# A change to a kernel

A Trainium2 kernel in Tile. Each change is traced through the code before it is run; then its result is given, and at the end why.

## The inputs

From the reference program:

~~~python
D_MODEL = 1024
BATCH = 1
SEQ = 256
DEPTH = 2
N_A_LAYERS = DEPTH // 2
N_B_LAYERS = DEPTH - N_A_LAYERS
N_DENSE = (DEPTH + 1) // 2
N_MOE = DEPTH // 2
CONV_K = 31
N_HEADS = 16
HEAD_DIM = D_MODEL // N_HEADS
MOBA_BLOCK = 256
MOBA_TOPK = 3
Q_CHUNK = 32
D_FF = ((8 * D_MODEL // 3 + 255) // 256) * 256
N_EXPERTS = 8
TOP_K_EXPERTS = 2
D_FF_EXPERT = 7 * D_MODEL // 2
ALPHA = (2.0 * DEPTH) ** 0.25
BETA = (8.0 * DEPTH) ** -0.25
LN_EPS = 1e-5
NEG_INF = -1e30
ADA_INIT = 0.5
kernel_name = "yoco_conformer_moba_deepnorm_moe"
_drawn_inputs = setup_inputs
def setup_inputs(seed: int = 0) -> dict:
    key = jax.random.key(seed)
    ks = jax.random.split(key, 32)
    D = D_MODEL
    def nrm(k, shape, std):
        return jax.random.normal(k, shape, dtype=jnp.float32) * std
    return {
        "x": nrm(ks[0], (BATCH, SEQ, D), 1.0),
        "c": nrm(ks[1], (BATCH, D), 1.0),
        "ada_w": nrm(ks[2], (DEPTH, D, 6 * D), ADA_INIT * D ** -0.5),
        "ada_b": nrm(ks[3], (DEPTH, 6 * D), 0.01),
        "ln_g": 1.0 + nrm(ks[4], (DEPTH, 2, D), 0.05),
        "ln_b": nrm(ks[5], (DEPTH, 2, D), 0.01),
        "conv_in_w": nrm(ks[6], (N_A_LAYERS, D, 2 * D), D ** -0.5),
        "conv_in_b": nrm(ks[7], (N_A_LAYERS, 2 * D), 0.01),
        "conv_dw_w": nrm(ks[8], (N_A_LAYERS, CONV_K, D), CONV_K ** -0.5),
        "conv_dw_b": nrm(ks[9], (N_A_LAYERS, D), 0.01),
        "conv_norm_g": 1.0 + nrm(ks[10], (N_A_LAYERS, D), 0.05),
        "conv_norm_b": nrm(ks[11], (N_A_LAYERS, D), 0.01),
        "conv_out_w": nrm(ks[12], (N_A_LAYERS, D, D), BETA * D ** -0.5),
        "conv_out_b": nrm(ks[13], (N_A_LAYERS, D), 0.01),
        "kv_ada_w": nrm(ks[14], (D, 2 * D), ADA_INIT * D ** -0.5),
        "kv_ada_b": nrm(ks[15], (2 * D,), 0.01),
        "w_kv": nrm(ks[16], (D, 2 * D), D ** -0.5),
        "w_q": nrm(ks[17], (N_B_LAYERS, D, D), D ** -0.5),
        "w_o": nrm(ks[18], (N_B_LAYERS, D, D), BETA * D ** -0.5),
        "ffn_w13": nrm(ks[19], (N_DENSE, D, 2 * D_FF), D ** -0.5),
        "ffn_w2": nrm(ks[20], (N_DENSE, D_FF, D), BETA * D_FF ** -0.5),
        "router_w": nrm(ks[21], (N_MOE, D, N_EXPERTS), D ** -0.5),
        "router_b": nrm(ks[22], (N_MOE, N_EXPERTS), 0.01),
        "moe_w13": nrm(ks[23], (N_MOE, N_EXPERTS, D, 2 * D_FF_EXPERT), D ** -0.5),
        "moe_w2": nrm(ks[24], (N_MOE, N_EXPERTS, D_FF_EXPERT, D), BETA * D_FF_EXPERT ** -0.5),
    }
def setup_inputs(seed=0):
    import zlib
    import numpy as np
    out = dict(_drawn_inputs(seed))
    spreads = {}
    factors = {'ada_b': 3.382,
     'conv_in_b': 5.185,
     'conv_dw_b': 4.795,
     'conv_norm_g': 2.732,
     'conv_norm_b': 20.804,
     'conv_out_b': 3.24,
     'kv_ada_b': 5.922,
     'router_b': 3.058}
    for name, (base, spread) in spreads.items():
        noise = np.random.default_rng([zlib.crc32(name.encode()), seed]).standard_normal(out[name].shape)
        drawn = base * np.exp(spread * noise) if base else spread * noise
        out[name] = jnp.asarray(drawn.astype(out[name].dtype))
    for name, factor in factors.items():
        out[name] = (out[name] * factor).astype(out[name].dtype)
    return out
~~~

## The kernel

This version passes the check below. Parts that the changes do not touch are left out, as marked.

~~~python
import math
from contextlib import ExitStack
import numpy as np
import concourse.bass as bass
import concourse.tile as tile
from concourse import mybir
from concourse.masks import make_identity
from concourse._compat import with_exitstack
F32 = mybir.dt.float32
F32R = mybir.dt.float32r
I32 = mybir.dt.int32
U32 = mybir.dt.uint32
AF = mybir.ActivationFunctionType
ALU = mybir.AluOpType
AX = mybir.AxisListType
P = 128
D = 1024
KB = D // P
S = 256
NT = S // P
CK = 31
H = 16
DH = 64
FF = 2816
NE = 8
FE = 3584
CAP = 128
ALPHA = (2.0 * 2) ** 0.25
EPS = 1e-5
SLOPES = [2.0 ** (-8.0 * (h + 1) / H) for h in range(H)]
MASKED = 2.56e32
_INS = ["x", "c", "ada_w", "ada_b", "ln_g", "ln_b", "conv_in_w", "conv_in_b", "conv_dw_w", "conv_dw_b",
        "conv_norm_g", "conv_norm_b", "conv_out_w", "conv_out_b", "kv_ada_w", "kv_ada_b", "w_kv", "w_q",
        "w_o", "ffn_w13", "ffn_w2", "router_w", "router_b", "moe_w13", "moe_w2"]
CONV_VECTOR = (((0, 0, CK), (2, 0, CK)), ((4, 0, CK), (5, 18, CK)))
CONV_POOL = ((1, 0, CK), (3, 0, CK), (5, 0, 18))
CONV_TENSOR = (6, 7)
@with_exitstack
def build(ctx: ExitStack, tc: tile.TileContext, a: dict, dbg: dict | None = None):
    nc = tc.nc
    cpool = ctx.enter_context(tc.tile_pool(name="cpool", bufs=1))
    wraw = ctx.enter_context(tc.tile_pool(name="wraw", bufs=6))
    wsp = ctx.enter_context(tc.tile_pool(name="wsp", bufs=3))
    act = ctx.enter_context(tc.tile_pool(name="act", bufs=1))
    tmp = ctx.enter_context(tc.tile_pool(name="tmp", bufs=2))
    small = ctx.enter_context(tc.tile_pool(name="small", bufs=2))
    psum = ctx.enter_context(tc.tile_pool(name="psum", bufs=4, space=bass.MemoryType.PSUM))
    def dump(name, ap):
        if dbg is not None and name in dbg:
            nc.sync.dma_start(dbg[name], ap)
    def after(*ins):
        stack = ExitStack()
        for i in ins:
            stack.enter_context(tc.issue_after(i.ins))
        return stack
    def mmps(name):
        return psum.tile([P, 512], F32, tag="mm", name=name, bufs=3)
    def accps(name):
        return psum.tile([P, 512], F32, tag="acc", name=name)
    def sideps(name):
        return psum.tile([P, 512], F32, tag="side", name=name, bufs=1)
    crows = small.tile([KB, P], F32, tag="crows", name="crows", bufs=1)
    nc.sync.dma_start(crows[:], a["c"][0].rearrange("(k p) -> k p", p=P))
    dwrows = tmp.tile([124, 2, P], F32, tag="g32", name="dwrows")
    nc.scalar.dma_start(dwrows[:], a["conv_dw_w"][0].rearrange("j (k p) -> (j k) p", p=P)
                        .rearrange("(u r) p -> r u p", u=2))
    ident = cpool.tile([P, P], F32, name="ident")
    make_identity(nc, ident)
    ones = cpool.tile([P, P], F32, name="ones")
    nc.gpsimd.memset(ones[:], 1.0)
    ps = mmps("ps_c")
    nc.tensor.transpose(ps[:, :KB], crows[:], ident[:KB, :KB])
    cact = cpool.tile([P, KB], F32, name="cact")
    nc.scalar.activation(cact[:], ps[:, :KB], AF.Sigmoid)
    nc.vector.tensor_tensor(cact[:], cact[:], ps[:, :KB], op=ALU.mult)
    crep = cpool.tile([P, KB, 32], F32, name="crep")
    nc.vector.tensor_copy(crep[:], cact[:, :, None].to_broadcast([P, KB, 32]))
    rows = tmp.tile([104, P], F32, tag="h32", name="rows")
# ... lines 79 to 85 left out
    dwT = cpool.tile([P, CK * KB], F32, name="dwT")
    ps = mmps("ps_dw")
# ... lines 88 to 90 left out
    C_IN_B, C_DW_B, C_NG, C_NB, C_LNG, C_LNB = 0, 16, 24, 32, 40, 72
    xtm = act.tile([P, NT, D], F32, tag="xtm", name="xtm")
    def columns():
        cols = cpool.tile([P, 104], F32, name="cols")
        ps = mmps("ps_cols")
        nc.tensor.transpose(ps[:, :104], rows[:], ident[:104, :104])
        nc.vector.tensor_copy(cols[:], ps[:, :104])
        return cols
    spare = {"e2_0_256": ("cd", 4), "eu0_1024_0": ("cd", 4), "eu0_1024_1": ("xtm", 1)}
    def load(src, shape, name, parts=1):
        if name in spare:
            tag, bufs = spare.pop(name)
            t = act.tile([P] + list(shape), F32, tag=tag, name=name, bufs=bufs)
        else:
            t = wraw.tile([P] + list(shape), F32, tag="raw", name=name)
        n = shape[0] // parts
        for i in range(parts):
            last_load[:] = [nc.sync.dma_start(t[:, i * n:(i + 1) * n], src[:, i * n:(i + 1) * n])]
        return t
    last_load = []
    last_split, last_mm, last_norm, last_gt = [], [], [], []
    def split(raw, shape, name, spare=False, parts=1):
        if spare:
            hi, lo = [act.tile([P] + list(shape), F32R, tag="cd", name=f"{name}_{u}", bufs=4) for u in "hl"]
        else:
            hi = wsp.tile([P] + list(shape), F32R, tag="whi", name=name + "_h")
            lo = wsp.tile([P] + list(shape), F32R, tag="wlo", name=name + "_l")
        n = shape[0] // parts
        for i in range(parts):
            ks = slice(i * n, (i + 1) * n)
            ia = nc.scalar.activation(hi[:, ks], raw[:, ks], AF.Copy)
            iv = nc.vector.tensor_tensor(lo[:, ks], raw[:, ks], hi[:, ks].bitcast(F32), op=ALU.subtract)
        last_split[:] = [ia, iv]
        return hi, lo
    def wtile(src, shape, name, spare=False, parts=1):
        return split(load(src, shape, name, parts), shape, name, spare, parts)
    def mm3(out, l, r, start, stop):
        (lh, ll), (rh, rl) = l, r
        nc.tensor.matmul(out, lh, rh, start=start, stop=False)
        nc.tensor.matmul(out, ll, rh, start=False, stop=False)
        return nc.tensor.matmul(out, lh, rl, start=False, stop=stop)
    class Ada:
        def __init__(self, w, b, name):
            self.w, self.b, self.name, self.k, self.raw = w, b, name, [0, 0], {}
            self.ps = sideps(name + "_ps")
        def fetch(self, h, n=KB // 2):
            for q in range(self.k[h], min(KB // 2, self.k[h] + n)):
                if (h, q) not in self.raw:
                    self.raw[h, q] = load(self.w[q * 2 * P:(q + 1) * 2 * P, h * D:(h + 1) * D]
                                          .rearrange("(j p) n -> p j n", p=P), [2, D], f"{self.name}_w{h}{q}",
                                              2 if (self.name, h, q) == ("e00", 0, 3) else 1)
        def step(self, h, n=KB // 2):
            self.fetch(h, n)
            for q in range(self.k[h], min(KB // 2, self.k[h] + n)):
                raw = self.raw.pop((h, q))
                for j in range(2):
                    for g in range(4):
                        nc.tensor.matmul(self.ps[32 * g:32 * g + 32, h * 256:(h + 1) * 256], crep[:, 2 * q + j, :],
                                         raw[:, j, g * 256:(g + 1) * 256], start=(q == 0 and j == 0),
                                         stop=(q == KB // 2 - 1 and j == 1))
            self.k[h] = min(KB // 2, self.k[h] + n)
        def done(self, h):
            self.step(h)
            bias = tmp.tile([P, 256], F32, tag="adab", name=f"{self.name}_b{h}", bufs=2)
            nc.sync.dma_start(bias[:], self.b[h * D:(h + 1) * D].rearrange("(g n) -> g n", g=4)[:, None, :]
                              .to_broadcast([4, 32, 256]))
            e = small.tile([P, 256], F32, tag="adae", name=f"{self.name}_e{h}", bufs=2)
            nc.vector.tensor_tensor(e[:], self.ps[:, h * 256:(h + 1) * 256], bias[:], op=ALU.add)
            return e
    def ada_cols(e, name):
        c = small.tile([P, KB], F32, tag="adac", name=name + "_c", bufs=9)
        ps = mmps(name + "_tr")
        for m in range(2):
            nc.tensor.transpose(ps[:, m * P:(m + 1) * P], e[:, m * P:(m + 1) * P], ident[:])
        nc.vector.tensor_copy(c[:].rearrange("p (g m) -> p g m", g=4),
                              ps[:, :2 * P].rearrange("p (m g r) -> p g m r", m=2, g=4)[:, :, :, 0])
        return c
    def row_parts(e, name):
        for g in range(4):
            ps = mmps(f"{name}_ps{g}")
            gs = slice(32 * g, 32 * g + 1)
            nc.tensor.matmul(ps[:, :256], ones[gs, :], e[gs, :], start=True, stop=True)
            yield slice(g * 256, (g + 1) * 256), ps[:, :256]
    def gate_row(e, name):
        r = act.tile([P, D], F32, tag="grow", name=name, bufs=1)
        for sl, ps in row_parts(e, name):
            nc.scalar.activation(r[:, sl], ps, AF.Copy, bias=1.0)
        return r
    def row_bcast(src, name, tag="row", bufs=2):
        r = act.tile([P, D], F32, tag=tag, name=name, bufs=bufs)
        nc.sync.dma_start(r[:], src[None, :].to_broadcast([P, D]))
        return r
    def affine(sc, sh, ln, name):
        A = small.tile([P, KB], F32, tag="affA", name=name + "_A", bufs=4)
        B = small.tile([P, KB], F32, tag="affB", name=name + "_B", bufs=4)
# ... lines 186 to 195 left out
    def pair8(name, tag, shape=(KB, S)):
        n = {"ab": 2, "cd": 4}[tag]
        return [act.tile([P] + list(shape), F32R, tag=tag, name=f"{name}_{u}", bufs=n) for u in "hl"]
    def to_dmajor(src, name):
        pss = [accps(f"{name}_tr{q}") for q in range(KB // 2)]
        for t in range(NT):
            for q in range(KB // 2):
                for j in range(2):
                    k = 2 * q + j
                    tr = nc.tensor.transpose(pss[q][:, j * S + t * P:j * S + (t + 1) * P],
                                             src[:, t, k * P:(k + 1) * P], ident[:])
        last_mm[:] = [tr]
        return pss
    def modulate(pss, aff, name, tag):
        (A, B), (hh, hl) = aff, pair8(name, tag)
        for q, ps in enumerate(pss):
            h32 = tmp.tile([P, 2, S], F32, tag="h32", name=f"{name}_f{q}")
            ks = slice(2 * q, 2 * q + 2)
            for j in range(2):
                k = 2 * q + j
                la = nc.scalar.activation(h32[:, j, :], ps[:, j * S:(j + 1) * S], AF.Identity,
                                          scale=A[:, k:k + 1], bias=B[:, k:k + 1])
            nc.vector.tensor_copy(hh[:, ks, :], h32[:])
            lv = nc.vector.tensor_tensor(hl[:, ks, :], h32[:], hh[:, ks, :].bitcast(F32), op=ALU.subtract)
        return (hh, hl), (la, lv)
    def rstd_of(var, name, n=1, out=None):
        w = small.tile([P, 3, n], F32, tag=f"lnw{n}", name=name + "_w")
# ... lines 223 to 236 left out
    def post_ln(acc, G, XB, name):
        xhat = XB if acc is None else act.tile([P, NT, D], F32, tag="big0", name=name)
        for t in range(NT):
            st = small.tile([P, 2, 6], F32, tag="bnst", name=f"{name}_st{t}")
# ... lines 241 to 246 left out
            mv = small.tile([P, 2], F32, tag="bnmv", name=f"{name}_mv{t}")
# ... lines 248 to 252 left out
    def ln_rows(ln):
        l, i = divmod(ln, 2)
        return row_bcast(a["ln_g"][l, i], f"lng{ln}"), row_bcast(a["ln_b"][l, i], f"lnb{ln}")
    def next_xb(xhat, rows, name):
        xb = act.tile([P, NT, D], F32, tag="xtm", name=name)
        g, b = rows
        for t in range(NT):
            for n in range(2):
                ns = slice(n * 512, (n + 1) * 512)
                nc.vector.scalar_tensor_tensor(xb[:, t, ns], xhat[:, t, ns], ALPHA, g[:, ns], op0=ALU.mult,
                                               op1=ALU.mult)
        for t in range(NT):
            for n in range(2):
                ns = slice(n * 512, (n + 1) * 512)
                nc.vector.scalar_tensor_tensor(xb[:, t, ns], b[:, ns], ALPHA, xb[:, t, ns], op0=ALU.mult, op1=ALU.add)
        return xb
    def rows_tm(acc, tiles, nrows):
        for t in range(NT):
            ts = slice(t * P, (t + 1) * P)
            for n in range(2):
                cs = slice(n * 512, (n + 1) * 512)
                for r0, (gh, gl, b0), (wh, wl) in tiles:
                    for j in range(2):
                        last_mm[:] = [mm3(acc[t][n][:], (gh[:, b0 + j, ts], gl[:, b0 + j, ts]), (wh[:, j, cs], wl[:, j, cs]),
                            r0 + j * P == 0, r0 + j * P == nrows - P)]
    def row_tile(w, r0, name, spare=False):
        return wtile(w[r0:r0 + 2 * P, :].rearrange("(k p) n -> p k n", p=P), [2, D], f"{name}{r0}", spare)
    def proj_tm(hT, w, name, behind=()):
        acc = [[accps(f"{name}_a{t}{n}") for n in range(2)] for t in range(NT)]
        tiles = [(q * 2 * P, (hT[0], hT[1], 2 * q), w[q] if isinstance(w, list) else row_tile(w, q * 2 * P, name))
                 for q in range(KB // 2)]
        for i, part in enumerate((tiles[:1], tiles[1:2], tiles[2:])):
            with after(*behind[i:i + 1]):
                rows_tm(acc, part, D)
        return acc
    def coltile(w, c0, width, q, name, parts=1):
        n = 2048 // width
        return wtile(w[q * n * P:(q + 1) * n * P, c0:c0 + width].rearrange("(k p) n -> p k n", p=P), [n, width],
                     f"{name}_{q}", parts=parts)
    def colchunk(w, c0, width, name, lead=(), parts=1):
        return list(lead) + [coltile(w, c0, width, q, name, parts) for q in range(len(lead), KB * width // 2048)]
    def dmajor(ps, tiles, hT):
        k0 = 0
        for wh, wl in tiles:
            n = wh.shape[1]
            for f in range(2 * len(ps)):
                out = ps[f // 2][:, f % 2 * S:(f % 2 + 1) * S]
                fs = slice(f * P, (f + 1) * P)
                for k in range(n):
                    mm3(out, (wh[:, k, fs], wl[:, k, fs]), (hT[0][:, k0 + k, :], hT[1][:, k0 + k, :]),
                        k0 + k == 0 and f % 2 == 0, k0 + k == KB - 1 and f % 2 == 1)
            k0 += n
    aw, ab = a["ada_w"], a["ada_b"]
    def ada_group(l, g, name):
        return Ada(aw[l, :, g * 2048:(g + 1) * 2048], ab[l, g * 2048:(g + 1) * 2048], name)
    dgs = {}
    def tap_w(i, j):
        return dwT[:, j * KB + i:j * KB + i + 1]
    def conv_diag(i, u):
        dgs[i, u] = act.tile([P, 16, P], F32, tag="cd", name=f"dg{i}_{u}", bufs=4)
        for j in range(16 * u, min(CK, 16 * u + 16)):
            nc.scalar.activation(dgs[i, u][:, j % 16, :], ident[:], AF.Copy, scale=tap_w(i, j))
    for i, u in ((CONV_TENSOR[0], 0), (CONV_TENSOR[0], 1), (CONV_TENSOR[1], 0)):
# ... lines 316 to 324 left out
    A, B = affine(c00c[:], c00h[:], None, "aff0")
    hT, behind = modulate(xps, (A, B), "h0", "ab")
    U = act.tile([P, KB, S + CK - 1], F32, tag="big0", name="U")
    nc.gpsimd.memset(U[:, :, 0:CK - 1], 0.0)
    dw = act.tile([P, KB, S], F32, tag="cd", name="dw", bufs=4)
    win = a["conv_in_w"][0]
    def conv_vector(grp):
        dst, ps = {}, [accps(f"cvv{i}") for i, _, _ in grp]
        for u, (i, j0, j1) in enumerate(grp):
            dst[i] = dw[:, i, :] if j0 == 0 else tmp.tile([P, S], F32, tag="g32", name=f"cp{i}")[:]
# ... lines 335 to 345 left out
    def conv_pool(i, j0, j1):
        nc.scalar.activation(dw[:, i, :], U[:, i, j0:j0 + S], AF.Identity, scale=tap_w(i, j0),
                             bias=cols[:, C_DW_B + i:C_DW_B + i + 1])
        for b0 in range(j0 + 1, j1, 4):
            pr = tmp.tile([P, 4, S], F32, tag="gm", name=f"pr{i}_{b0}")
            for j in range(b0, min(j1, b0 + 4)):
                nc.scalar.activation(pr[:, j - b0, :], U[:, i, j:j + S], AF.Copy, scale=tap_w(i, j))
                nc.gpsimd.tensor_tensor(dw[:, i, :], dw[:, i, :], pr[:, j - b0, :], op=ALU.add)
    def conv_tensor(i):
        ps = mmps(f"cv{i}")
        for j in range(CK):
            nc.tensor.matmul(ps[:, :S], dgs[i, j // 16][:, j % 16, :], U[:, i, j:j + S], start=(j == 0),
                             stop=(j == CK - 1))
        nc.scalar.activation(dw[:, i, :], ps[:, :S], AF.Identity, bias=cols[:, C_DW_B + i:C_DW_B + i + 1])
    for ch in range(4):
        with after(*(() if ch == 0 else behind)):
            wg = colchunk(win, D + ch * 256, 256, f"cig{ch}", parts=1 if ch else 2)
        ps = mmps(f"cgp{ch}")
        sg = tmp.tile([P, 2, S], F32, tag="h32", name=f"sg{ch}")
# ... lines 365 to 371 left out
        ps = mmps(f"cap{ch}")
# ... lines 373 to 380 left out
    parts = {}
# ... lines 382 to 399 left out
    bst = small.tile([P, NT, KB // 2, 6], F32, tag="cnst", name="cn_st", bufs=1)
    for i, k0 in enumerate((0, 2, 4, 6)):
        ps = mmps(f"cn_tr{k0}")
# ... lines 403 to 407 left out
    mv = small.tile([P, NT, 2], F32, tag="cnmv", name="cn_mv", bufs=1)
    for t in range(NT):
        nc.vector.bn_aggr(mv[:, t, :], bst[:, t])
    rn = small.tile([P, 2, NT], F32, tag="cnrn", name="cn_rn", bufs=1)
    rc = rstd_of(mv[:, :, 1], "cn", n=NT)
    dgm = tmp.tile([P, 2 * NT, P], F32, tag="g32", name="cn_dg")
# ... lines 414 to 429 left out
    for q in range(KB // 2):
        ks = slice(2 * q, 2 * q + 2)
# ... lines 432 to 434 left out
        z32 = tmp.tile([P, 2, S], F32, tag="h32", name=f"z{q}")
# ... lines 436 to 447 left out
    lead = [coltile(w13, 0, 512, 0, "fa0")]
# ... lines 449 to 453 left out
    ekv = Ada(a["kv_ada_w"], a["kv_ada_b"], "ekv")
# ... lines 455 to 462 left out
    def ffn_up(c0, width, lead=()):
        nb = width // P
        gt = act.tile([P, 2, nb, S], F32R, tag="cd", name=f"gt{c0}", bufs=4)
# ... lines 466 to 470 left out
        for q, ps in enumerate(pss):
            ss.append(tmp.tile([P, 512], F32, tag="h32", name=f"s{c0}_{q}"))
# ... lines 473 to 476 left out
        for q, ps in enumerate(pss):
            g = tmp.tile([P, 512], F32, tag="g32", name=f"g{c0}_{q}")
            nc.vector.tensor_tensor(g[:], ss[q][:], ps[:], op=ALU.mult)
            ghq = gh[:, 2 * q:2 * q + 2, :].rearrange("p k s -> p (k s)")
            nc.scalar.activation(ghq, g[:], AF.Copy)
            nc.vector.tensor_tensor(gl[:, 2 * q:2 * q + 2, :].rearrange("p k s -> p (k s)"), g[:],
                                    ghq.bitcast(F32), op=ALU.subtract)
        return [(c0 + 2 * q * P, (gh, gl, 2 * q)) for q in range(nb // 2)]
    def ffn_down(parts):
        rows_tm(acc, [(r0, b0, row_tile(w2, r0, "f2_")) for r0, b0 in parts], FF)
    pend = []
    for i, c0 in enumerate(range(0, FF, 512)):
        if i == 0:
            with after(last[1]):
                nxt = ffn_up(c0, 512, lead)
            with after(last_split[1]):
                xb = next_xb(xh0, lnr, "xb1")
            lnr = ln_rows(1)
        else:
            nxt = ffn_up(c0, min(512, FF - c0))
        if i == 0:
            G02 = gate_row(G02e, "G02")
        if i < 2:
            ekv.step(i)
        if i == 2:
            ckvh, ckvc = [ada_cols(ekv.done(h), f"ckv{h}") for h in range(2)]
            e10 = ada_group(1, 0, "e10")
        if i in (3, 4):
            e10.step(i - 3)
        if i == 4:
            c10h, c10c = [ada_cols(e10.done(h), f"c10{h}") for h in range(2)]
            e11 = ada_group(1, 1, "e11")
        while len(pend) > 1:
            ffn_down([pend.pop(0)])
        pend += nxt
    while len(pend) > 2:
        ffn_down([pend.pop(0)])
    ffn_down(pend)
    wkv, wq, wo = a["w_kv"], a["w_q"][0], a["w_o"][0]
    lead = [coltile(wq, 0, 512, 0, "qk0q")]
    e11.fetch(0)
    e11.fetch(1)
    with after(*last_mm):
        e11.step(0)
    xh1 = post_ln(acc, G02, xb, "xh1")
    dump("xh1", xh1[:])
    aq, akv = affine(c10c[:], c10h[:], 1, "affq"), affine(ckvc[:], ckvh[:], 1, "affkv")
    pss = to_dmajor(xh1, "x2")
    with after(*last_mm):
        e11.step(1)
    hq, last = modulate(pss, aq, "hq", "cd")
    with after(*last):
        lead.append(coltile(wq, 0, 512, 1, "qk0q"))
    hkv, last = modulate(pss, akv, "hkv", "ab")
    qT = act.tile([P, KB, S], F32, tag="big0", name="qT")
    kT = act.tile([P, KB, S], F32, tag="cd", name="kT", bufs=4)
    V = act.tile([P, NT, D], F32, tag="cd", name="V", bufs=4)
# ... lines 534 to 549 left out
    SP = [(0, P), (P, P + S)]
    dist = act.tile([P, P + S], F32, tag="dist", name="dist")
# ... lines 552 to 557 left out
    def scores(hb, bank):
        sc = act.tile([P, 2, P + S], F32, tag="cd", name=f"sc{hb}", bufs=4)
        mx = small.tile([P, NT, 2], F32, tag="mx", name=f"mx{hb}")
        sm = small.tile([P, NT, 2], F32, tag="sm", name=f"sm{hb}")
        for u in range(2):
            us = slice(u * DH, (u + 1) * DH)
            pss = bank(f"pss{hb}_{u}")
            for t, (c0, c1) in enumerate(SP):
                nc.tensor.matmul(pss[:, c0:c1], qT[us, hb, t * P:(t + 1) * P], kT[us, hb, :c1 - c0],
                                 start=True, stop=True)
            nc.vector.scalar_tensor_tensor(sc[:, u, :], dist[:], -SLOPES[2 * hb + u], pss[:, :P + S],
                                           op0=ALU.mult, op1=ALU.add)
        for t, (c0, c1) in enumerate(SP):
            nc.vector.tensor_reduce(mx[:, t, :], sc[:, :, c0:c1], axis=AX.X, op=ALU.max, negate=True)
            for u in range(2):
                nc.scalar.activation(sc[:, u, c0:c1], sc[:, u, c0:c1], AF.Exp, bias=mx[:, t, u:u + 1],
                                     accum_out=sm[:, t, u:u + 1])
        nc.vector.reciprocal(sm[:], sm[:])
        for t, (c0, c1) in enumerate(SP):
            for u in range(2):
                nc.vector.tensor_scalar(sc[:, u, c0:c1], sc[:, u, c0:c1], sm[:, t, u:u + 1], None, op0=ALU.mult)
        return sc
    scs = {hb: scores(hb, mmps) for hb in range(2)}
    acc = proj_tm(hkv, wkv[:, D:2 * D], "vproj")
    e12 = ada_group(1, 2, "e12")
    c12c = ada_cols(e12.done(0), "c12c")
    for t in range(NT):
        for n in range(2):
            nc.scalar.activation(V[:, t, n * 512:(n + 1) * 512], acc[t][n][:], AF.Copy)
    oh, ol = pair8("o", "ab")
    pvs = []
    for hb in range(KB):
        sc = scs.pop(hb)
        pso = mmps(f"pso{hb}")
        PT = tmp.tile([P, 2, S + P], F32, tag="gm", name=f"PT{hb}")
        psT = [mmps(f"psT{hb}_{u}") for u in range(2)]
        for u in range(2):
            for t, (c0, c1) in enumerate(SP):
                for kt in range(t + 1):
                    d0 = t * P if kt == 0 else S
                    nc.tensor.transpose(psT[u][:, d0:d0 + P], sc[:, u, c0 + kt * P:c0 + (kt + 1) * P], ident[:])
            nc.scalar.activation(PT[:, u, :], psT[u][:, :S + P], AF.Copy)
        for u in range(2):
            us = slice(u * DH, (u + 1) * DH)
            vs = slice((2 * hb + u) * DH, (2 * hb + u + 1) * DH)
            nc.tensor.matmul(pso[us, 0:S], V[:, 0, vs], PT[:, u, 0:S], start=True, stop=False)
            pvs.append(nc.tensor.matmul(pso[us, P:S], V[:, 1, vs], PT[:, u, S:S + P], start=False, stop=True))
        nc.scalar.activation(oh[:, hb, :], pso[:, :S], AF.Copy)
        nc.vector.tensor_tensor(ol[:, hb, :], pso[:, :S], oh[:, hb, :].bitcast(F32), op=ALU.subtract)
        if hb + 2 < KB:
            scs[hb + 2] = scores(hb + 2, accps)
    acc = proj_tm((oh, ol), wo, "wo", [pvs[0], pvs[0], pvs[-1]])
    lead = [coltile(a["moe_w13"][0, 0], 0, 512, 0, "eu0_0")]
    sel = cpool.tile([P, NE], F32, name="sel")
# ... lines 612 to 614 left out
    rw = act.tile([P, KB, 32], F32, tag="dist", name="rw")
    nc.gpsimd.memset(rw[:], 0.0)
    nc.sync.dma_start(rw[:, :, :NE], a["router_w"][0].rearrange("(k p) e -> p k e", p=P))
    rb = act.tile([P, NE], F32, tag="rb", name="rb")
    nc.sync.dma_start(rb[:], a["router_b"][0][None, :].to_broadcast([P, NE]))
    ioe = small.tile([P, CAP], F32, tag="ioe", name="ioe", bufs=1)
    nc.gpsimd.iota(ioe[:], pattern=[[1, CAP]], base=0, channel_multiplier=0, allow_small_or_imprecise_dtypes=True)
    tri = cpool.tile([P, P], F32, name="tri")
    nc.gpsimd.affine_select(out=tri[:], in_=ones[:], pattern=[[1, P]], compare_op=ALU.is_gt, fill=0.0, base=0,
                            channel_multiplier=-1)
    xh2 = post_ln(acc, G11, xb, "xh2")
    dump("xh2", xh2[:])
    with after(*last_mm):
        e12.step(1)
    pss = to_dmajor(xh2, "x3")
    A, B = affine(c12c[:], c11h[:], 2, "aff3")
    psl = mmps("logits")
    for q, ps in enumerate(pss):
        h32 = tmp.tile([P, 2, S], F32, tag="h32", name=f"r_f{q}")
        for j in range(2):
            k = 2 * q + j
            if j == 0:
                la = nc.scalar.activation(h32[:, j, :], ps[:, j * S:(j + 1) * S], AF.Identity, scale=A[:, k:k + 1],
                                          bias=B[:, k:k + 1])
            else:
                lv = nc.vector.tensor_scalar(h32[:, j, :], ps[:, j * S:(j + 1) * S], A[:, k:k + 1], B[:, k:k + 1],
                                             op0=ALU.mult, op1=ALU.add)
            g = k % 4
            nc.tensor.matmul(psl[32 * g:32 * g + 32, :S], rw[:, k, :], h32[:, j, :], start=(k < 4), stop=(k >= 4))
    lgT = tmp.tile([P, S], F32, tag="g32", name="lgT")
    nc.scalar.activation(lgT[:], psl[:, :S], AF.Copy)
    psl = mmps("logits_t")
    for t in range(NT):
        nc.tensor.matmul(psl[:, t * NE:(t + 1) * NE], lgT[:, t * P:(t + 1) * P], sel[:], start=True, stop=True)
    xgh, xgl = pair8("xg", "ab", (NT, D))
    for t in range(NT):
        with after(*([la] if t else [])):
            nc.scalar.activation(xgh[:, t, :], xh2[:, t, :], AF.Copy)
            nc.gpsimd.tensor_tensor(xgl[:, t, :], xh2[:, t, :], xgh[:, t, :].bitcast(F32), op=ALU.subtract)
    lg = small.tile([P, NT, NE], F32, tag="lg", name="lg", bufs=1)
    nc.vector.tensor_tensor(lg[:], psl[:, :NT * NE].rearrange("p (t e) -> p t e", t=NT),
                            rb[:, None, :].to_broadcast([P, NT, NE]), op=ALU.add)
    dump("lg", lg[:])
    top = small.tile([P, NT, 8], F32, tag="top", name="top", bufs=1)
    tix = small.tile([P, NT, 8], U32, tag="tix", name="tix", bufs=1)
# ... lines 660 to 662 left out
    tif = small.tile([P, NT, 2], F32, tag="tif", name="tif", bufs=1)
    nc.vector.tensor_copy(tif[:], tix[:, :, 0:2])
    pick = small.tile([P, NT, 2, NE], F32, tag="pick", name="pick", bufs=1)
    nc.vector.tensor_tensor(pick[:], ioe[:, None, None, :NE].to_broadcast([P, NT, 2, NE]),
                            tif[:, :, :, None].to_broadcast([P, NT, 2, NE]), op=ALU.is_equal)
    M = small.tile([P, NT, NE], F32, tag="M", name="M", bufs=1)
    nc.vector.tensor_tensor(M[:], pick[:, :, 0, :], pick[:, :, 1, :], op=ALU.add)
    psp = mmps("pos")
# ... lines 671 to 673 left out
    m1 = small.tile([P, NT, NE], F32, tag="m1", name="m1", bufs=1)
    nc.vector.tensor_scalar(m1[:], M[:], -4096.0, 4096.0, op0=ALU.mult, op1=ALU.add)
    pos = small.tile([P, NT, NE], F32, tag="pos", name="pos", bufs=1)
    last_pos = nc.vector.tensor_tensor(pos[:], m1[:], psp[:, 0:2 * NE].rearrange("p (t e) -> p t e", t=NT), op=ALU.add)
    pos2 = small.tile([P, NT, NE], F32, tag="pos2", name="pos2", bufs=1)
    gates = small.tile([P, NT, NE], F32, tag="gates", name="gates", bufs=1)
    cmi = small.tile([P, 1], I32, tag="cmi", name="cmi", bufs=1)
    w01 = small.tile([P, 2, NT], F32, tag="w01", name="w01", bufs=1)
    nc.vector.tensor_tensor(w01[:, 1, :], top[:, :, 1], top[:, :, 0], op=ALU.subtract)
    nc.scalar.activation(w01[:, 1, :], w01[:, 1, :], AF.Exp)
    def route_rest():
        nc.vector.tensor_scalar(w01[:, 0, :], w01[:, 1, :], 1.0, None, op0=ALU.add)
        nc.vector.reciprocal(w01[:, 0, :], w01[:, 0, :])
        nc.vector.tensor_tensor(w01[:, 1, :], w01[:, 1, :], w01[:, 0, :], op=ALU.mult)
        for t in range(NT):
            nc.vector.tensor_scalar(gates[:, t, :], pick[:, t, 0, :], w01[:, 0, t:t + 1], None, op0=ALU.mult)
            nc.vector.scalar_tensor_tensor(gates[:, t, :], pick[:, t, 1, :], w01[:, 1, t:t + 1], gates[:, t, :],
                                           op0=ALU.mult, op1=ALU.add)
        nc.vector.tensor_scalar(pos2[:], pos[:], -float(CAP), None, op0=ALU.add)
        psn = mmps("cnt")
        nc.tensor.matmul(psn[:, 0:NE], ones[:], M[:, 0, :], start=True, stop=False)
        nc.tensor.matmul(psn[:, 0:NE], ones[:], M[:, 1, :], start=False, stop=True)
        cmax = small.tile([P, 1], F32, tag="cmax", name="cmax", bufs=1)
        nc.vector.tensor_reduce(cmax[:], psn[:, 0:NE], axis=AX.X, op=ALU.max)
        nc.vector.tensor_copy(cmi[:], cmax[:])
    class Gather:
        def __init__(self, e0, n, posx, name):
            self.n, self.name = n, name
            self.oneh = tmp.tile([P, NT, n, CAP], F32R, tag="oneh", name=name + "_P", bufs=1)
            for t in range(NT):
                for i in range(n):
                    self.last = nc.vector.tensor_scalar(self.oneh[:, t, i, :], ioe[:], posx[:, t, e0 + i:e0 + i + 1],
                                                        None, op0=ALU.is_equal)
            self.xe = [act.tile([P, 2, KB, CAP], F32R, tag="cd", name=f"{name}_x{i}", bufs=4) for i in range(n)]
            self.pt = [act.tile([P, S], F32R, tag="pt", name=f"{name}_pt{i}", bufs=4) for i in range(n)]
        def block(self, k, bank=mmps):
            n, w = self.n, self.n * CAP
            ps = bank(f"{self.name}_ps{k}")
            for t in range(NT):
                for u, src in enumerate((xgh, xgl)):
                    nc.tensor.matmul(ps[:, :w], src[:, t, k * P:(k + 1) * P],
                                     self.oneh[:, t].rearrange("p n c -> p (n c)"),
                                     start=(t == 0 and u == 0), stop=(t == NT - 1 and u == 1))
            x32 = tmp.tile([P, n, CAP], F32, tag="h32", name=f"{self.name}_f{k}")
            nc.scalar.activation(x32[:].rearrange("p n c -> p (n c)"), ps[:, :w], AF.Identity, scale=A[:, k:k + 1],
                                 bias=B[:, k:k + 1])
            for i in range(n):
                hi = self.xe[i][:, 0, k, :]
                nc.vector.tensor_copy(hi, x32[:, i, :])
                self.last = nc.vector.tensor_tensor(self.xe[i][:, 1, k, :], x32[:, i, :], hi.bitcast(F32),
                                                    op=ALU.subtract)
        def transposes(self):
            for i in range(self.n):
                ps = sideps(f"{self.name}_pt{i}")
                for t in range(NT):
                    nc.tensor.transpose(ps[:, t * P:(t + 1) * P], self.oneh[:, t, i, :].bitcast(F32), ident[:])
                nc.scalar.activation(self.pt[i][:], ps[:, :S], AF.Copy)
        def result(self):
            return [(x[:, 0], x[:, 1], p) for x, p in zip(self.xe, self.pt)]
    def exp_up(e, j, xe, lead=()):
        w = a["moe_w13"][0, e]
        ps = []
        for c0 in (j * 512, FE + j * 512):
            wt = colchunk(w, c0, 512, f"eu{e}_{c0}", lead)
            lead = ()
            ps.append(mmps(f"eup{e}_{c0}"))
            for k in range(KB):
                wh, wl = wt[k // 4]
                last_mm[:] = [mm3(ps[-1][:], (xe[0][:, k, :], xe[1][:, k, :]), (wh[:, k % 4, :], wl[:, k % 4, :]), k == 0,
                                   k == KB - 1)]
        pa, pb = ps
        s = tmp.tile([P, 512], F32, tag="h32", name=f"es{e}_{j}")
        g = tmp.tile([P, 512], F32, tag="g32", name=f"eg{e}_{j}")
        nc.scalar.activation(s[:], pa[:], AF.Silu)
        nc.vector.tensor_tensor(g[:], s[:], pb[:], op=ALU.mult)
        pt = sideps(f"ept{e}_{j}")
        for m in range(4):
            nc.tensor.transpose(pt[:, m * P:(m + 1) * P], g[:, m * P:(m + 1) * P], ident[:])
        gt = tmp.tile([P, 2, 4, CAP], F32R, tag="gm", name=f"egt{e}_{j}")
        gh, gl = gt[:, 0], gt[:, 1]
        ghf = gh.rearrange("p m c -> p (m c)")
        ia = nc.scalar.activation(ghf, pt[:], AF.Copy)
        iv = nc.vector.tensor_tensor(gl.rearrange("p m c -> p (m c)"), pt[:], ghf.bitcast(F32), op=ALU.subtract)
        last_gt[:] = [ia, iv]
        return e, j, gh, gl
    oacc = {}
    def exp_down(e, j, gh, gl):
        if j == 0:
            oacc[e] = [accps(f"eo{e}_{n}") for n in range(2)]
        o = oacc[e]
        w = a["moe_w2"][0, e]
        if e == NE - 1 and j == FE // 512 - 1:
            for n in range(2):
                src = w[j * 512:(j + 1) * 512, n * 512:(n + 1) * 512].rearrange("(k p) n -> p k n", p=P)
                parts = [(0, 4)] if n == 0 else [(0, 2), (2, 4)]
                name = f"e2_{e}_last{n}"
                raw = wraw.tile([P, 4, 512], F32, tag="raw", name=name)
                hi = wsp.tile([P, 4, 512], F32R, tag="whi", name=name + "_h")
                lo = wsp.tile([P, 4, 512], F32R, tag="wlo", name=name + "_l")
                for k0, k1 in parts:
                    nc.sync.dma_start(raw[:, k0:k1], src[:, k0:k1])
                for k0, k1 in parts:
                    with after(*last_gt[1 - n:]):
                        nc.scalar.activation(hi[:, k0:k1], raw[:, k0:k1], AF.Copy)
                        nc.vector.tensor_tensor(lo[:, k0:k1], raw[:, k0:k1], hi[:, k0:k1].bitcast(F32),
                                                op=ALU.subtract)
                for u, (x, y) in enumerate(((gh, hi), (gl, hi), (gh, lo))):
                    for m in range(4):
                        nc.tensor.matmul(o[n][:], x[:, m, :], y[:, m, :], start=False, stop=u == 2 and m == 3)
            return
        for q in range(2):
            r0 = j * 512 + q * 256
            wh, wl = wtile(w[r0:r0 + 256, :].rearrange("(k p) n -> p k n", p=P), [2, D], f"e2_{e}_{r0}")
            for jj in range(2):
                m = 2 * q + jj
                for n in range(2):
                    ns = slice(n * 512, (n + 1) * 512)
                    mm3(o[n][:], (gh[:, m, :], gl[:, m, :]), (wh[:, jj, ns], wl[:, jj, ns]),
                        j == 0 and m == 0, j == FE // 512 - 1 and m == 3)
    def weigh(e):
        o = oacc.pop(e)
        om = act.tile([P, 2, 2, 512], F32R, tag="big0", name=f"om{e}")
        for n in range(2):
            ns = slice(n * 512, (n + 1) * 512)
            og = tmp.tile([P, 512], F32, tag="g32", name=f"og{e}_{n}")
            nc.vector.tensor_tensor(og[:], o[n][:], G12[:, ns], op=ALU.mult)
            nc.scalar.activation(om[:, n, 0, :], og[:], AF.Copy)
            nc.vector.tensor_tensor(om[:, n, 1, :], og[:], om[:, n, 0, :].bitcast(F32), op=ALU.subtract)
        return om
    def combine(e, om, pt, n):
        ns = slice(n * 512, (n + 1) * 512)
        for t in range(NT):
            ps = mmps(f"cb{e}_{n}{t}")
            nc.tensor.matmul(ps[:], pt[:, t * P:(t + 1) * P], om[:, n, 0, :], start=True, stop=False)
            nc.tensor.matmul(ps[:], pt[:, t * P:(t + 1) * P], om[:, n, 1, :], start=False, stop=True)
            onto(e, ps, t, ns)
    def onto(e, ps, t, ns):
        nc.vector.scalar_tensor_tensor(xb[:, t, ns], ps[:], gates[:, t, e:e + 1], xb[:, t, ns], op0=ALU.mult,
                                       op1=ALU.add)
    def finish(e, pt):
        o = oacc.pop(e)
        for n in range(2):
            ns = slice(n * 512, (n + 1) * 512)
            og = tmp.tile([P, 512], F32, tag="g32", name=f"og{e}_{n}")
            nc.vector.tensor_tensor(og[:], o[n][:], G12[:, ns], op=ALU.mult)
            for t in range(NT):
                ps = mmps(f"cb{e}_{n}{t}")
                nc.tensor.matmul(ps[:], pt[:, t * P:(t + 1) * P].bitcast(F32), og[:], start=True, stop=True)
                onto(e, ps, t, ns)
    def experts(posx, name, lead=None, first=None, fin=None):
        gat = Gather(0, 2, posx, f"{name}0")
        hot = gat.last
        for k in range(KB):
            gat.block(k, accps)
        xes = gat.result()
        pend = None
        for e in range(NE):
            for j in range(FE // 512):
                if first is not None and e == 0 and 1 <= j < 4:
                    first[j - 1]()
                if e == j == 0 and first is not None:
                    with after(hot):
                        lead.append(coltile(a["moe_w13"][0, 0], 0, 512, 1, "eu0_0"))
                    with after(gat.last):
                        nxt = exp_up(e, j, xes[e], lead)
                    with after(gat.last, *last_mm):
                        gat.transposes()
                else:
                    nxt = exp_up(e, j, xes[e])
                    if e == j == 0:
                        gat.transposes()
                if e > 0 and j in (2, 3) and first is not None:
                    combine(e - 1, om, xes[e - 1][2], j - 2)
                if pend is not None:
                    exp_down(*pend)
                if e > 0 and j == 0:
                    if first is not None:
                        om = weigh(e - 1)
                    else:
                        finish(e - 1, xes[e - 1][2])
                pend = nxt
                if e % 2 and e < NE - 1:
                    if j == 1:
                        gat = Gather(e + 1, 2, posx, f"{name}{e + 1}")
                    elif 2 <= j < 6:
                        gat.block(2 * j - 4)
                        gat.block(2 * j - 3)
                    elif j == 6:
                        gat.transposes()
                        xes += gat.result()
                if e == NE - 1 and j == 0 and fin is not None:
                    fin()
        exp_down(*pend)
        finish(NE - 1, xes[NE - 1][2])
    fin = []
    def fin_rows():
        fin.append(row_bcast(a["ln_g"][1, 1], "fin_g"))
        fin.append(row_bcast(a["ln_b"][1, 1], "fin_b"))
    G12 = None
    def gate2():
        nonlocal G12
        G12 = gate_row(e12.done(1), "G12")
    def resid():
        nonlocal xb
        xb = next_xb(xh2, lnr, "xb3")
    experts(pos, "g", lead, (route_rest, gate2, resid), fin_rows)
    g, b = fin
    mvf = small.tile([P, NT, 2], F32, tag="mvf", name="mvf", bufs=1)
    rf = small.tile([P, NT], F32, tag="rf", name="rf", bufs=1)
    xo = act.tile([P, NT, D], F32, tag="big0", name="xo")
    def final_norm(name):
        for t in range(NT):
            st = small.tile([P, 2, 6], F32, tag="bnst", name=f"{name}_st{t}")
            for n in range(2):
                nc.vector.bn_stats(st[:, n, :], xb[:, t, n * 512:(n + 1) * 512])
            nc.vector.bn_aggr(mvf[:, t, :], st[:])
        rstd_of(mvf[:, :, 1], name, NT, rf[:])
        for t in range(NT):
            for n in range(2):
                ns = slice(n * 512, (n + 1) * 512)
                nc.vector.scalar_tensor_tensor(xo[:, t, ns], xb[:, t, ns], mvf[:, t, 0:1], g[:, ns], op0=ALU.subtract,
                                               op1=ALU.mult)
    final_norm("xo")
    nmax = nc.values_load(cmi[0:1, 0:1], min_val=0, max_val=S)
    with tc.If(nmax > CAP):
        experts(pos2, "v")
        final_norm("xov")
    for t in range(NT):
# ... lines 902 to 906 left out
def kernel(**inputs):
# ... lines 908 to 914 left out
    for name in _INS:
        v = _np.ascontiguousarray(inputs[name])
        arrays[f"in_{name}_dram"] = v
        args[name] = nc.dram_tensor(f"in_{name}_dram", v.shape, _mybir.dt.from_np(v.dtype), kind="ExternalInput").ap()
    args["out"] = nc.dram_tensor("out_0_dram", (1, S, D), F32, kind="ExternalOutput").ap()
# ... lines 920 to 924 left out
~~~

## The check

Each version is built for the chip and then run in the instruction-level simulator with its race detector on. The run must end, and the outputs must be finite and agree with the reference within bounds. A version can fail by a data race, a semaphore race, a deadlock, NaN or inf, wrong values, a read of memory that it has not written, or a refusal by the build. The simulator fills memory that was never written with NaN and refuses most reads of bytes that still belong to an earlier tile. Tile gives a tile its slot at its first write; tiles of one tag take their slots in the order in which the code first writes them, while other ready work may be reordered; a deadlock over slots is found when the kernel is built. The race detector takes semaphore waits and drains, with what follows from them, as order. Queue order serves between TensorE's matmuls and transposes, except in the row-tile case below; on another engine it does not order a compute instruction's write after an earlier compute instruction's read, whatever the distance. It also counts as data races, when nothing orders them, two engines on one PSUM bank and 32-partition quadrant, reads included; two matmuls from different row tiles of one tiling mode into one bank and quadrant; and two Pool instructions in which different Q7 cores both read or both write the same 16 partitions, the cores being counted from each operand's start partition. A wait on an engine's compute instruction covers its earlier compute instructions. Most reads of SBUF or PSUM bytes last written under another tensor's name are refused, padding included.

## Change 1, to the kernel above

~~~diff
--- before.py
+++ after.py
@@ -829,8 +829,9 @@
         pend = None
         for e in range(NE):
             for j in range(FE // 512):
-                if first is not None and e == 0 and 1 <= j < 4:
-                    first[j - 1]()
+                if first is not None and (e, j) in first:
+                    with after(*last_gt):
+                        first[e, j]()
                 if e == j == 0 and first is not None:
                     with after(hot):
                         lead.append(coltile(a["moe_w13"][0, 0], 0, 512, 1, "eu0_0"))
@@ -854,7 +855,8 @@
                 pend = nxt
                 if e % 2 and e < NE - 1:
                     if j == 1:
-                        gat = Gather(e + 1, 2, posx, f"{name}{e + 1}")
+                        with after(*last_gt):
+                            gat = Gather(e + 1, 2, posx, f"{name}{e + 1}")
                     elif 2 <= j < 6:
                         gat.block(2 * j - 4)
                         gat.block(2 * j - 3)
@@ -876,7 +878,7 @@
     def resid():
         nonlocal xb
         xb = next_xb(xh2, lnr, "xb3")
-    experts(pos, "g", lead, (route_rest, gate2, resid), fin_rows)
+    experts(pos, "g", lead, {(0, 1): route_rest, (0, 4): gate2, (0, 6): resid}, fin_rows)
     g, b = fin
     mvf = small.tile([P, NT, 2], F32, tag="mvf", name="mvf", bufs=1)
     rf = small.tile([P, NT], F32, tag="rf", name="rf", bufs=1)
~~~

### Trace

1. The hunks, in order.
   - Hunk 1: `first` becomes a dictionary keyed by `(e, j)`. Each call is traced under `with after(*last_gt)`, so its ScalarE and VectorE instructions get edges to `ia` and `iv` of the latest `exp_up`.
   - Hunk 2: `Gather(e + 1, ...)` at odd `e`, `j == 1` is traced under the same guard. This touches `oneh` (tag "oneh", bufs=1), its VectorE compares, and the tags "cd" and "pt".
   - Hunk 3: `route_rest` stays at (0,1), `gate2` moves from (0,2) to (0,4), and `resid` moves from (0,3) to (0,6). These touch "mm" PSUM, "adab", "adae", "grow" and "xtm", and they read the `e12` PSUM tile of tag "side".

2. Is `last_gt` filled before its first use? At (0,0) the key is absent. `exp_up(0, 0)` then runs `last_gt[:] = [ia, iv]`, so at (0,1) the list holds the pair of (0,0). At (0,4) it holds the pair of (0,3), and at (0,6) that of (0,5), because the call precedes the same trip's `exp_up`. At hunk 2 it holds the pair of (1,1), (3,1) or (5,1).

3. Do the values still exist before their readers? `G12` is first read in `weigh(0)`, at e=1, j=0, after (0,4). `xb` and `gates` are first used by `combine` at e=1, j=2, after (0,6) and (0,1). In the "v" run, `first` is None and the old results are reused. `cmi` is written in `route_rest`, long before `values_load`. In program order the delays are harmless.

4. Hunk 2: can `Gather` wait in a circle? Its compares go behind `iv` of (1,1). That `iv` needs `xes[1]`, built by the first Gather, and the side bank, whose earlier users are earlier tiles. None of these needs Gather 2. `gat.block` begins at j=2, after it. In "v", the pair belongs to the same If body. No cycle is visible from this hunk.

5. `route_rest` at (0,1): its VectorE instructions go behind `iv` of (0,0). The "cnt" tile takes an "mm" slot and is released by `tensor_reduce` and nothing later. By itself this needs only that (0,0) completes, which depends on the side bank, examined next.

6. `gate2` reads PSUM: `e12.done(1)` executes `nc.vector.tensor_tensor(e[:], self.ps[:, h * 256:(h + 1) * 256], bias[:], op=ALU.add)`. Here `self.ps = sideps(...)`, with tag "side", bufs=1: one slot. The matmuls into it ran before, through `e12.done(0)` and `e12.step(1)`, so `done(1)` adds no matmul. The add is therefore the last accessor of the `e12` tile, and the slot cannot pass on before it.

7. Who takes that slot next? In code order, `pt = sideps(f"ept0_0")` in `exp_up(0, 0)`, then `g0_pt0` and `g0_pt1` from `gat.transposes()`, then `ept0_1`, `ept0_2`, `ept0_3`. All are first written in this order, and each waits for the previous tenant's release. So `ept0_0` waits for the add in `gate2`, although that add is coded later. In the passing kernel the add had no edge. It needed only the `e12` matmuls and the `bias` DMA, and could be issued ahead of the VectorE work waiting on the side bank.

8. Does the new edge change that? At (0,4), `after(*last_gt)` binds `gate2`'s VectorE instructions to `iv` of (0,3), which is `nc.vector.tensor_tensor(gl..., pt[:], ghf..., op=ALU.subtract)` reading `ept0_3`. The chain then reads:
   - the add waits for `iv` (0,3);
   - `iv` (0,3) waits for the transposes into `ept0_3`;
   - these wait for the side slot, behind `ept0_2` back to `ept0_0`;
   - `ept0_0` waits for release of the `e12` tile;
   - that release waits for the add.
   
   The circle is closed. Even the pair of (0,0) would close it, since `ept0_0` already waits on the add.

9. Could something break the circle? The edge is without a semaphore, but it still orders the add after `iv` on VectorE's one queue, so the scheduler cannot pull it forward. No second "side" buffer exists: every `sideps` call names `bufs=1`. `e12` is not copied out of PSUM earlier, because `c12c` took half 0 only.

10. `resid` at (0,6): its VectorE instructions go behind the pair of (0,5), write the new `xb` in "xtm", and read `xh2` and `lnr`. "xtm" also served `eu0_1024_1`, a load in `exp_up(0, 2)` that is coded earlier and needs nothing from `resid`. No further fault is found there.

11. Weighing: hunk 2 and the moves of `route_rest` and `resid` show no fault of their own. The side-slot circle of steps 6 to 8 exists on every schedule and is met when slots are assigned, before any simulation. The forecast is a deadlock over slots found at the build.

Verdict before the run: it deadlocks (chance of passing: 4 in 100).

### Result

The version deadlocked.

~~~text
DeadlockException: Deadlock detected!
Tile fin_g_11695 (needed by I-11696, InstDMACopy from kernel.py::181) is waiting for a slot of tag 'row' of pool 'act' (bufs=2); all of that tag's slots are held by lnb2_3932, lng2_3930.
Tile ept0_0_5173 (needed by I-5174, InstMatmult from kernel.py::751) is waiting for a slot of tag 'side' of pool 'psum' (bufs=1); all of that tag's slots are held by e12_ps_4361.
Tile eg0_2_5402 (needed by I-5404, InstTensorTensor from kernel.py::748) is waiting for a slot of tag 'g32' of pool 'tmp' (bufs=2); all of that tag's slots are held by eg0_0_5170, eg0_1_5278.
Tile e2_0_768_h_5433 (needed by I-5435, InstActivation from kernel.py::121) is waiting for a slot of tag 'whi' of pool 'wsp' (bufs=3); all of that tag's slots are held by e2_0_0_h_5293, e2_0_256_h_5311, e2_0_512_h_5415.
Tile e2_0_1280_5553 (needed by I-5554, InstDMACopy from kernel.py::108) is waiting for a slot of tag 'raw' of pool 'wraw' (bufs=6); all of that tag's slots are held by e2_0_1024_5535, e2_0_768_5431, eu0_1536_0_5449, eu0_1536_1_5455, eu0_5120_0_5486, eu0_5120_1_5492.
If the tiles on a line above must be live at the same time, raise bufs= for their tag or give some of them another tag.
  line 922, in kernel: with _tile.TileContext(nc, schedule_with_timeline_sim=True) as tc:
~~~

## Trying a fix

Steps 6 to 8 found it: `ept0_0` waits for the one `side` slot, held by `e12_ps`, whose last reader is the guarded add in `e12.done(1)`. The repair must free that add and keep `gate_row` at (0,4); the `g32`, `whi` and `raw` lines are followers.

~~~diff
--- before.py
+++ after.py
@@ -873,7 +873,8 @@
         fin.append(row_bcast(a["ln_b"][1, 1], "fin_b"))
     G12 = None
+    G12e = e12.done(1)
     def gate2():
         nonlocal G12
-        G12 = gate_row(e12.done(1), "G12")
+        G12 = gate_row(G12e, "G12")
     def resid():
         nonlocal xb
~~~

The add now carries no edge and is coded before every later tenant of `side`, so `e12_ps` is released without `iv`. The result stays in one of two `adae` slots, which no printed later tile wants. The copies of `gate_row` wait only for an earlier `ia`, and `resid` frees `lng2` and `lnb2` before `fin_g` needs them. The remaining risk is a slot circle at the delayed `resid`, through `xtm` or `big0`; both are taken in code order, so it weighs little. Chance of passing: 90 in 100.

The patched version passed the check.

The run confirms that freeing the add lets every slot be assigned and the check pass, though it was not run on a chip. The fault is cured; given up are only the guard on that add and the later place in the code of the add and its bias load, while `gate_row` stays guarded at (0,4). The bias load itself, issued from `nc.sync`, got no edge from the guard, which names only a ScalarE and a VectorE instruction. The `row` line of the message is a follower too: `lng2` and `lnb2` are held for `resid`, whose VectorE instructions wait for `iv` of (0,5). The forecast's "wait only for an earlier `ia`" is false: those copies also wait for their row matmuls. Hunk 2 was not tested alone.

## Why change 1 failed

The deciding rule is slot order, here on a tag with one buffer: a later tile can be written only after every use of the tile that held its slot. An added edge must therefore not put such a use behind work that depends, directly or through other instructions, on the later tile. The rule comes from the code and the stated slot order. Before the change, `gate2` was coded at (0,2) with no edge, so its add could be issued ahead of the `ept` tiles.

On a chip. The build stops while the instructions are being ordered, so no program exists and nothing reaches a chip.

The trace in hindsight. Steps 6 to 8 decided it, and the message confirms the middle link by name. Step 9's closing of the ways out is borne out by the build's refusal. The patched version keeps hunk 2, `route_rest` at (0,1) and `resid` at (0,6) and passes, which bears out steps 4, 5 and 10 in that combination; no run tested these parts alone. No second fault showed.

To carry over. When a block of instructions is put behind an edge to a later result, look in it for the last use of any tile whose slot a later tile of the same tag must take, and check whether the instruction waited on depends, directly or through others, on that later tile. A `bufs=1` tag is the plainest case, but a tag with more buffers closes the same circle once all its slots are held by tiles whose last use waits, directly or through others, for the later tile.
